# A change to a kernel

A Trainium2 kernel in raw Bass. Each change is traced through the code before it is run; then its result is given, and at the end why.

## The inputs

From the reference program:

~~~python
D_MODEL = 1024
BATCH = 1
SEQ = 256
DEPTH = 2
GRID_W = 64
CTX_LEN = 256
HEAD_DIM = 64
N_HEADS_A = 8
N_KV_A = 2
N_HEADS_B = 8
N_KV_B = 2
N_HEADS_N = 8
BRANCH_WIDTH = 8 * HEAD_DIM
N_BRANCHES = 3
Q_BLOCK = 128
WINDOW = 128
NA_ROWS = 8
NA_COLS = 16
ROPE_THETA = 10000.0
N_EXPERTS = 16
N_GROUPS = 4
EXPERTS_PER_GROUP = N_EXPERTS // N_GROUPS
TOP_K = 2
D_FF_EXPERT = 512
EPS = 1e-6
NEG_INF = -1e30
ATTN_SCALE = HEAD_DIM ** -0.5
IN_SPLITS = (N_HEADS_A * HEAD_DIM, N_KV_A * HEAD_DIM, N_KV_A * HEAD_DIM,
             N_HEADS_B * HEAD_DIM, N_KV_B * HEAD_DIM, N_KV_B * HEAD_DIM,
             N_HEADS_N * HEAD_DIM, N_HEADS_N * HEAD_DIM, N_HEADS_N * HEAD_DIM,
             N_BRANCHES * D_MODEL)
IN_COLS = sum(IN_SPLITS)
IN_OFFSETS = tuple(int(o) for o in np.cumsum(IN_SPLITS)[:-1])
kernel_name = 'hybrid_dit_parallel_attn_moe'
_drawn_inputs = setup_inputs
def setup_inputs(seed: int = 0) -> dict:
    key = jax.random.key(seed)
    ks = jax.random.split(key, 24)
    def nrm(k, shape, s):
        return jax.random.normal(k, shape, jnp.float32) * s
    return {
        'x': nrm(ks[0], (BATCH, SEQ, D_MODEL), 1.0),
        'c': nrm(ks[1], (BATCH, D_MODEL), 1.0),
        'ctx': nrm(ks[2], (BATCH, CTX_LEN, D_MODEL), 1.0),
        'c_ctx': nrm(ks[3], (D_MODEL,), 1.0),
        'w_mod': nrm(ks[4], (DEPTH, D_MODEL, 6 * D_MODEL), 0.5 * D_MODEL ** -0.5),
        'b_mod': nrm(ks[5], (DEPTH, 6 * D_MODEL), 0.02),
        'norm1': 1.0 + nrm(ks[6], (DEPTH, D_MODEL), 0.1),
        'norm2': 1.0 + nrm(ks[7], (DEPTH, D_MODEL), 0.1),
        'w_in': nrm(ks[8], (DEPTH, D_MODEL, IN_COLS), D_MODEL ** -0.5),
        'q_norm_a': 1.0 + nrm(ks[9], (DEPTH, HEAD_DIM), 0.1),
        'k_norm_a': 1.0 + nrm(ks[10], (DEPTH, HEAD_DIM), 0.1),
        'sink_b': nrm(ks[11], (DEPTH, N_HEADS_B), 1.0),
        'rpb_n': nrm(ks[12], (DEPTH, N_HEADS_N, 2 * NA_ROWS - 1, 2 * NA_COLS - 1), 0.5),
        'w_branch': nrm(ks[13], (DEPTH, N_BRANCHES, BRANCH_WIDTH, D_MODEL), BRANCH_WIDTH ** -0.5),
        'w_out': nrm(ks[14], (DEPTH, D_MODEL, D_MODEL), D_MODEL ** -0.5),
        'w_router': nrm(ks[15], (D_MODEL, N_EXPERTS), D_MODEL ** -0.5),
        'router_bias': nrm(ks[16], (N_EXPERTS,), 0.01),
        'w_e_gate': nrm(ks[17], (DEPTH, N_EXPERTS, D_MODEL, D_FF_EXPERT), D_MODEL ** -0.5),
        'w_e_up': nrm(ks[18], (DEPTH, N_EXPERTS, D_MODEL, D_FF_EXPERT), D_MODEL ** -0.5),
        'w_e_down': nrm(ks[19], (DEPTH, N_EXPERTS, D_FF_EXPERT, D_MODEL), D_FF_EXPERT ** -0.5),
        'final_norm': 1.0 + nrm(ks[20], (D_MODEL,), 0.1),
    }
def setup_inputs(seed=0):
    import zlib
    import numpy as np
    out = dict(_drawn_inputs(seed))
    spreads = {}
    factors = {'q_norm_a': 5.666, 'k_norm_a': 3.109, 'sink_b': 8.0}
    for name, (base, spread) in spreads.items():
        noise = np.random.default_rng([zlib.crc32(name.encode()), seed]).standard_normal(out[name].shape)
        drawn = base * np.exp(spread * noise) if base else spread * noise
        out[name] = jnp.asarray(drawn.astype(out[name].dtype))
    for name, factor in factors.items():
        out[name] = (out[name] * factor).astype(out[name].dtype)
    return out
~~~

## The kernel

This version passes the check below. Parts that the changes do not touch are left out, as marked.

~~~python
from contextlib import ExitStack
import concourse.bass as bass
from concourse import mybir
F32 = mybir.dt.float32
F16 = mybir.dt.float16
BF16 = mybir.dt.bfloat16
I32 = mybir.dt.int32
ALU = mybir.AluOpType
ACT = mybir.ActivationFunctionType
AX = mybir.AxisListType.X
P = 128
D = 1024
KD = D // P
L = 2
SEQ, CTX = 256, 256
NT = (SEQ + CTX) // P
NLAT = SEQ // P
DH = 64
H = 8
NB = 3
BW = H * DH
GRID_W = 64
CW = 512
NE = 16
NBIAS = 4
NPROB = 6
HALF = P // 2
HEAVY = (7, 2)
NG = 4
DFF = 512
CAP = P
PASS = NE * CAP
NMOD = 6 * D // CW
RING = (0, 1, 3, 4, 2, 5)
FIRST = 4
FIRST_ORDER = (0, 2, 1, 3)
LATE = NMOD - FIRST
VEC = 3 * 2 * KD
SLOTS = 6
UNIT = KD * CW
EPS = 1e-6
NEG = -1e30
A, B, N = range(NB)
Q_COL = (0, 768, 1536)
KV_COL = (512, 1280)
KN_COL, VN_COL, GATE_COL = 2048, 2560, 3072
T_IDENT = 0
T_ROPEC = T_IDENT + P
T_ROPES = T_ROPEC + NLAT * DH
T_IOTA = T_ROPES + NLAT * DH
T_RANK = T_IOTA + P
T_EBASE = T_RANK + NE
T_EPS = T_EBASE + NE
T_COLS = T_EPS + 1
M_BAND = 0
M_COLWIN = M_BAND + NLAT * CW
M_COLS = M_COLWIN + SEQ
H_PRE = 0
H_ONE = H_PRE + P
H_TOK = H_ONE + P
H_COLS = H_TOK + NT
def queries(l):
    return range(NT if l == 0 else NLAT)
def proj_units(l):
    nq = len(queries(l))
    return [("kvab", NT), ("qa", nq), ("qb", nq), ("kn", NT), ("vn", NT), ("qn", nq)]
def proj_jobs(l):
    return [(u, t) for u, n in proj_units(l) for t in range(n)]
def att_pairs(l):
    return [(b, t, j) for b in range(NB) for t in queries(l) for j in range(H // 2)]
def head(b, j, side):
    return 2 * j + side if b == N else 4 * side + j
NAT = [sum(sum(u != "vn" for u, _ in proj_jobs(x)) for x in range(l + 1)) for l in range(L)]
def biased(b, t):
    return b == B or (b == N and t < NLAT)
def merge_jobs(l):
    return [(n, half, t) for n in range(NB) for half in range(2) for t in queries(l)]
def half_mods(l):
    if l == 0:
        return [(0, j, s) for j in range(FIRST, NMOD) for s in range(2)] + [(1, j, s) for j in range(FIRST) for s in range(2)]
    return [(1, j, 0) for j in range(FIRST, NMOD)]
def late_mods(l):
    steps = {}
    for i, (lm, j, _) in enumerate(half_mods(l)):
        steps.setdefault((lm, j), []).append(i)
    return [(lm, j, i[0], i[-1]) for (lm, j), i in steps.items()]
def stored(l, j):
    return LATE * l + j - FIRST
def before(jobs, l):
    return sum(len(jobs(x)) for x in range(l))
def full_rows(l, q):
    if q < 2:
        return True
    return q % 2 == 0 if l == 0 else q < 2 + HEAVY[l]
def first_row(l, q):
    return sum(CAP if full_rows(l, i) else HALF for i in range(q))
def fulls(n):
    return sum(full_rows(*divmod(i, NE)) for i in range(n))
def y_stores(l, q):
    return sum(1 if full_rows(*divmod(i, NE)) else 2 for i in range(NE * l + q + 1) if i % 2 == q % 2)
def stored_before(l, q):
    return y_stores(l, q) - (1 if full_rows(l, q) else 2)
def out_jobs(l):
    return [(t, half) for t in queries(l) for half in range(2)]
# ... lines 105 to 120 left out
    sections, landed, held, place = [], {}, {}, []
    total, last, done = [0] * SLOTS, [None] * SLOTS, [-SLOTS] * SLOTS
# ... lines 123 to 140 left out
def build(nc, t_in, out):
    x, c, ctx_in, c_ctx = t_in["x"], t_in["c"], t_in["ctx"], t_in["c_ctx"]
    sections, landed, held, place = plan_units()
    mod_d = nc.dram_tensor("mod_d", [L, 2, 6 * D], F32, kind="Internal").ap()
    hs_d = [nc.dram_tensor(f"hs_d{l}", [first_row(l, NE) + (NT - 1) * PASS, D], F32, kind="Internal").ap() for l in range(L)]
    h2_d = [nc.dram_tensor(f"h2_d{l}", [len(queries(l)) * P, D], F32, kind="Internal").ap() for l in range(L)]
    y_d = [nc.dram_tensor(f"y_d{l}", [first_row(l, NE) + (NT - 1) * PASS, D], F32, kind="Internal").ap() for l in range(L)]
    with ExitStack() as es:
        def sb(name, shape, dt=F32):
            return es.enter_context(nc.sbuf_tensor(name + "_sb", shape, dt))
        def sem(name):
            return es.enter_context(nc.semaphore(name))
        ring = sb("ring", [P, SLOTS, KD, CW])
        X = sb("X", [P, NT, D])
        HT = sb("HT", [P, KD, NT * P])
        QR = sb("QR", [P, NB * 4 * NT * P])
        KR = sb("KR", [P, 6 * D])
        MB = sb("MB", [P, 4 * D])
        WK = sb("WK", [P, 2 * D])
# ... lines 160 to 168 left out
        rstd = sb("rstd", [P, NT])
# ... lines 170 to 172 left out
        cT = sb("cT", [P, KD, 2])
# ... lines 174 to 188 left out
        unit = sb("unit", [P, 3])
# ... lines 190 to 192 left out
        bank = [es.enter_context(nc.psum_tensor(f"bank{i}", [P, CW], F32)) for i in range(8)]
        ident = tab[:, T_IDENT:T_IDENT + P]
        WR = [ring[:, s] for s in range(SLOTS)]
# ... lines 196 to 201 left out
        Y = KR[:, 0:4096].rearrange("p (t n) -> p t n", t=NT)
# ... lines 203 to 221 left out
        hn = [WK[:, D * i:D * i + D] for i in range(2)]
        PT = [WK[:, 1024 + 512 * i:1536 + 512 * i].rearrange("p (k q) -> p k q", k=4) for i in range(2)]
# ... lines 224 to 227 left out
        def bias_row(l, j):
            if j < NMOD - 2:
                return MB[0:2, D + CW * (j - FIRST):D + CW * (j - FIRST) + CW]
            return QR[0:2, CW * (j - NMOD + 2):CW * (j - NMOD + 2) + CW]
        def mod_out(l, j):
            return KR[0:2, 5 * D + CW * (j % 2):5 * D + CW * (j % 2) + CW]
        norm_row = KR[0:2, 4 * D:5 * D]
        vec_rows = KR[0:VEC, 0:P]
        diag = [WK[:, P * i:P * i + P] for i in range(2)]
        acc = [MB[:, CW * i:CW * i + CW] for i in range(2)] + [WK[:, D + CW * i:D + CW * i + CW] for i in range(2)]
        c_raw = HT[:, 0, 0:2 * KD].rearrange("p (s k) -> p s k", s=2)
        h2n = [QR[:, D * t:D * t + D] for t in range(NT)]
# ... lines 240 to 256 left out
        acc_used = sem("acc_used")
        gq_in = sem("gq_in")
        vec_in = sem("vec_in")
        vec_tr = sem("vec_tr")
        vec_ready = sem("vec_ready")
        mod_col = sem("mod_col")
        h_mod = sem("h_mod")
        cT_ready = sem("cT_ready")
        mod_mm = sem("mod_mm")
        mod_row = sem("mod_row")
# ... lines 267 to 271 left out
        dve_step = sem("dve_step")
        hn_ready = sem("hn_ready")
        h_tr = sem("h_tr")
        h_copied = sem("h_copied")
# ... lines 276 to 331 left out
        def releases(key):
            if key[0] == "mod":
                _, l, j = key
                if l == 0 and j < FIRST:
                    return mod_mm, FIRST_ORDER.index(j) + 1
                phase = 1 if l and j >= FIRST else 0
                return acc_ready, before(half_mods, phase) + 1 + next(
                    end for *block, first, end in late_mods(phase) if block == [l, j])
# ... lines 340 to 359 left out
        def _(eng):
# ... lines 361 to 373 left out
            def load(key, slot, prev):
# ... lines 375 to 385 left out
                for cols, src in source(key):
                    src = src.rearrange("(p k) n -> p k n" if key[0] == "mod" else "(k p) n -> p k n", p=P)
                    eng.dma_start(WR[slot][:, :, cols], src).then_inc(w_in_slot[slot], 16)
            def expert_source(l, e, j):
                w = t_in[("w_e_gate", "w_e_up", "w_e_down")[j]]
                w = w[l, e] if isinstance(e, int) else w[l, bass.ds(e, 1)].rearrange("o k n -> (o k) n")
                return w.rearrange("(k p) n -> p k n", p=P)
            def load_expert(l, q, e, j):
                slot = place[l][3 * (q % 2) + j]
                if q < 2:
                    eng.wait_ge(*releases(held[l, slot][0]))
                else:
                    n = NE * l + q - 1
                    eng.wait_ge((eg_mm, eu_mm, ed_mm)[j], n * (2 if j == 2 else 1))
                dst = wdown[slot] if j == 2 else WR[slot]
                eng.dma_start(dst, expert_source(l, e, j)).then_inc(w_in_slot[slot], 16)
            def load_bias(l, n):
                t, h = divmod(n, H)
                for half in range(2):
                    r = 2 * t + half
                    dst = bias[n % NBIAS][GRID_W * half:GRID_W * half + GRID_W].rearrange("c (i k) -> c i k", i=4)
                    eng.dma_start(dst, t_in["rpb"][l, h, 7 - r:11 - r].rearrange("i c k -> c i k"))\
                        .then_inc(bias_in[n % NBIAS], 16)
            def load_biases(l):
                pairs = att_pairs(l)
                first = before(att_pairs, l) + pairs.index((N, 0, 0))
                eng.wait_ge(nat_copied, NAT[l])
                for n in range(NLAT * H):
                    if n >= NBIAS:
                        eng.wait_ge(nm_ready, 2 * first + n - NBIAS + 1)
                    load_bias(l, n)
# ... lines 417 to 455 left out
        def _(eng):
            dma = eng.dma_start
            def load_bmod(l, dst, first, done):
                n = dst.shape[-1]
                dma(dst, t_in["b_mod"][l, CW * first:CW * first + n].unsqueeze(0).broadcast_to([2, n])).then_inc(done, 16)
            def load_norm(l, done):
                dma(norm_row, t_in["norm2"][l].unsqueeze(0).broadcast_to([2, D])).then_inc(done, 16)
            def store_mod(l, j):
                eng.wait_ge(mod_row, stored(l, j) + 1)
                dma(mod_d[l, :, CW * j:CW * j + CW], mod_out(l, j)).then_inc(mod_store[stored(l, j) % 4], 16)
            def mod_stored(l):
                for i in range(4):
                    eng.wait_ge(mod_store[i], 4 * LATE * (l + 1))
            def load_modb(l, first):
                for s in range(2):
                    for a, part in ((0, first + 1), (1, first)):
                        dma(modb[:, s, a], mod_d[l, s, part * D:(part + 1) * D].unsqueeze(0).broadcast_to([P, D]))\
                            .then_inc(modb_in, 16)
# ... lines 474 to 484 left out
            def load_gout(l, part):
                for s in range(2):
                    dma(gout[:, s], mod_d[l, s, part * D:(part + 1) * D].unsqueeze(0).broadcast_to([P, D]))\
                        .then_inc(gout_in, 16)
            for l in range(L):
# ... lines 490 to 530 left out
                def load_rows(q):
                    n = NE * l + q
                    rows = CAP if full_rows(l, q) else HALF
                    if q >= 2:
                        eng.wait_ge(hg_tr, n if q == 2 else n - 1)
                    dma(hg[q % 2][0:rows], hs_d[l][first_row(l, q):first_row(l, q) + rows]).then_inc(hg_in[q % 2], 16)
                load_rows(2)
                for q in range(NE):
# ... lines 539 to 545 left out
                    else:
                        for half in range(2):
                            rows = slice(first_row(l, q), first_row(l, q) + HALF)
                            dma(y_d[l][rows, CW * half:CW * half + CW],
                                yd[q % 2][HALF * half:HALF * half + HALF, 0:CW]).then_inc(y_out[q % 2], 16)
                for i in range(2):
                    eng.wait_ge(y_out[i], 16 * y_stores(l, NE - 2 + i))
                def gather_outputs(table):
                    for t in range(nq):
                        for k in range(2):
                            eng.indirect_dma_start(ygat[t][k], None, table,
                                                   bass.IndirectOffsetOnAxis(ap=slot_i[:, k, t:t + 1], axis=0))\
                                .then_inc(ygat_in[t], 16)
# ... lines 559 to 579 left out
            for t in range(NLAT):
                eng.wait_ge(hn_ready, NT * 3 + NLAT + t + 1)
                dma(out[0, P * t:P * t + P], hn[t % 2]).then_inc(out_store, 16)
            eng.wait_ge(out_store, 16 * NLAT)
        @block.scalar
        def _(eng):
# ... lines 586 to 591 left out
            eng.wait_ge(c_in, 32)
            act(cT[:, :, :].rearrange("p k s -> p s k"), c_raw, ACT.Silu).then_inc(cT_ready, 1)
            eng.wait_ge(x_in, 16 * NLAT)
            n_norm = 0
            def norm_root(t, squares):
                nonlocal n_norm
                act(squares[t], X[:, t], ACT.Square, accum_out=ssq[:, t:t + 1]).then_inc(sq_done, 1)
                n_norm += 1
                eng.wait_ge(sq_done, n_norm)
                act(rms[:, t:t + 1], ssq[:, t:t + 1], ACT.Sqrt, bias=tab[:, T_EPS:T_EPS + 1], scale=1.0 / D)\
                    .then_inc(rms_done, 1)
            def copy_h(n, t):
                eng.wait_ge(h_tr, n + 1)
                for g in range(2):
                    src = bank[4 + 2 * (t % 2) + g][:, :].rearrange("p (k q) -> p k q", k=4)
                    act(HT[:, 4 * g:4 * g + 4, P * t:P * t + P], src, ACT.Copy).then_inc(h_copied, 1)
            def modulate_h(n, t):
                eng.wait_ge(h_tr, n + 1)
                strm = t // NLAT
                for k in range(KD):
                    src = bank[4 + 2 * (t % 2) + k // 4][:, P * (k % 4):P * (k % 4) + P]
                    ins = act(HT[:, k, P * t:P * t + P], src, ACT.Identity, bias=modc[:, 1, 0, strm, k:k + 1],
                              scale=modc[:, 1, 1, strm, k:k + 1])
                    if k % 4 == 3:
                        ins.then_inc(h_copied, 1)
            n_sq = 0
            n_nat = 0
            n_v = 0
            for l in range(L):
                nq = len(queries(l))
                if l == 0:
                    eng.wait_ge(tab_in, 16)
                    for s in range(2):
                        if s:
                            slot, count = landed["mod", 0, FIRST_ORDER[0]]
                            eng.wait_ge(w_in_slot[slot], count)
                            for t in range(NLAT):
                                eng.dma_start(X[:, NLAT + t], ctx_in[0, P * t:P * t + P]).then_inc(ctx_in_x, 16)
                            for t in range(NLAT):
                                copy_h(t, t)
                            eng.wait_ge(ctx_in_x, 16 * NLAT)
                        for t in range(NLAT):
                            norm_root(NLAT * s + t, junk[0])
                    for t in range(NLAT, NT):
                        copy_h(t, t)
                else:
                    eng.wait_ge(mod_col, 2 * FIRST)
                    for t in range(NT):
                        eng.wait_ge(x_moe, t + 1)
# ... lines 641 to 644 left out
                if l:
                    for i in range(4):
                        eng.wait_ge(mod_store[i], 4 * LATE)
                jobs = proj_jobs(l)
                late = []
                def copy_nat(u, t):
                    nonlocal n_nat
                    eng.wait_ge(nat_tr, n_nat + 1)
                    src = bank[4 + n_nat % 2][:, :].rearrange("p (j q) -> p j q", j=4)
                    cols = slice(P * t, P * t + P)
                    if u == "kvab":
                        dst = KR[:, 0:1024].rearrange("p (j n) -> p j n", j=2)[:, :, cols]
                        act(dst, src[:, 0:2], ACT.Copy).then_inc(nat_copied, 1)
                    else:
                        dst = kT[N] if u == "kn" else qT["abn".index(u[1])]
                        act(dst[:, :, cols], src, ACT.Copy).then_inc(nat_copied, 1)
                    n_nat += 1
# ... lines 662 to 744 left out
                def copy_hgT(q):
                    n = NE * l + q
                    eng.wait_ge(hg_tr, n + 1)
                    if n >= 2:
                        eng.wait_ge(eu_mm, n - 1)
                    if full_rows(l, q):
                        for g in range(2):
                            src = bank[6 + g][:, :].rearrange("p (k q) -> p k q", k=4)
                            act(hgT[q % 2][:, 4 * g:4 * g + 4], src, ACT.Copy).then_inc(hgT_copied, 1)
                    else:
                        src = bank[6][:, :].rearrange("p (k q) -> p k q", k=KD)
                        act(hgT[q % 2][:, :, 0:HALF], src, ACT.Copy).then_inc(hgT_copied, 1)
                def silu(q):
                    n = NE * l + q
                    eng.wait_ge(eg_mm, n + 1)
                    if n:
                        eng.wait_ge(ea_ready, n)
                    if full_rows(l, q):
                        act(esg, bank[0][:, :], ACT.Silu).then_inc(silu_done, 1)
                    else:
                        act(esg[0:HALF], bank[0][HALF:P, :], ACT.Silu).then_inc(silu_done, 1)
                def store_hi(q):
                    n = NE * l + q
                    if full_rows(l, q):
                        eng.wait_ge(ed_mm, 2 * n + 2)
                        if n >= 2:
                            eng.wait_ge(y_out[q % 2], 16 * stored_before(l, q))
                        act(yd[q % 2][:, CW:D], bank[5][:, :], ACT.Copy).then_inc(yd_hi, 1)
# ... lines 773 to 798 left out
        def _(eng):
            tt, ts, stt = eng.tensor_tensor, eng.tensor_scalar, eng.scalar_tensor_tensor
            steps = [0]
            def link(ins):
                ins.then_inc(dve_step, 1)
                steps[0] += 1
                eng.wait_ge(dve_step, steps[0])
            def finish_row(j, row):
                part, half = divmod(j, 2)
                if part == 4:
                    link(row)
                    stt(mod_out(0, j), mod_out(0, j), 1.0, norm_row[:, CW * half:CW * half + CW], ALU.add, ALU.mult)\
                        .then_inc(mod_row, 1)
                else:
                    row.then_inc(mod_row, 1)
            def columns_of(l, j, sums):
                part, half = divmod(j, 2)
                both = [P, 2, KD // 2]
                at = 2 * KD * (l + 1) + KD * part + KD // 2 * half
                dst = modc[:, l, part, :, KD // 2 * half:KD // 2 * (half + 1)]
                b = vec[:, at:at + KD // 2].unsqueeze(1).broadcast_to(both)
                made = tt(dst, sums[:, 0:KD].rearrange("p (c s) -> p s c", s=2), b, ALU.add)
                if part:
                    link(made)
                    at = KD * l + KD // 2 * half
                    gain = vec[:, at:at + KD // 2].unsqueeze(1).broadcast_to(both)
                    made = stt(dst, dst, 1.0, gain, ALU.add, ALU.mult)
                made.then_inc(mod_col, 1)
            def modulated_in_place(strm, ks):
                eng.wait_ge(h_copied, 2 * NLAT * (strm + 1))
                for k in ks:
                    h = HT[:, k, NLAT * P * strm:NLAT * P * (strm + 1)]
                    ts(h, h, modc[:, 0, 1, strm, k:k + 1], modc[:, 0, 0, strm, k:k + 1], ALU.mult, ALU.add)\
                        .then_inc(h_mod, 1)
            def half_mod(l, i):
                lm, j, strm = half_mods(l)[i]
                n = before(half_mods, l) + i
                slot, count = landed["mod", lm, j]
                eng.wait_ge(w_in_slot[slot], count)
                if n >= 4:
                    eng.wait_ge(acc_used, n // 2 - 1)
                a = acc[n % 4]
                link(ts(a, WR[slot][:, 0], cT[:, 0, strm:strm + 1], None, ALU.mult))
                for k in range(1, KD - 1):
                    link(stt(a, WR[slot][:, k], cT[:, k, strm:strm + 1], a, ALU.mult, ALU.add))
                stt(a, WR[slot][:, KD - 1], cT[:, KD - 1, strm:strm + 1], a, ALU.mult, ALU.add).then_inc(acc_ready, 1)
            def late_rows(l, m):
                lm, j, first, end = late_mods(l)[m]
                if m == 0:
                    eng.wait_ge(late_in[l][0], 32)
                if j == NMOD - 2:
                    eng.wait_ge(late_in[l][1], 16)
                pair = (before(half_mods, l) + end) // 2
                eng.wait_ge(acc_used, pair + 1)
                if j < FIRST:
                    columns_of(lm, j, bank[6 + pair % 2])
                    return
                if j >= FIRST + 2:
                    last_use = stored(lm, j - 2)
                    eng.wait_ge(mod_store[last_use % 4], 16 * (last_use // 4 + 1))
                sums = [bank[6 + pair % 2][HALF * side:HALF * side + 2, :] for side in range(2)]
                row = mod_out(lm, j)
                if first < end:
                    link(tt(row, sums[1], bias_row(lm, j), ALU.add))
                    finish_row(j, tt(row, row, sums[0], ALU.add))
                else:
                    finish_row(j, tt(row, sums[end % 2], bias_row(lm, j), ALU.add))
            n_hn = 0
            n_norm = 0
            def inverse_root(t):
                nonlocal n_norm
                n_norm += 1
                eng.wait_ge(rms_done, n_norm)
                link(eng.reciprocal(rstd[:, t:t + 1], rms[:, t:t + 1]))
            def modulated(t, dst):
                nonlocal n_hn
                s = 0 if t < NLAT else 1
                inverse_root(t)
                if n_hn >= 2:
                    eng.wait_ge(h_tr, n_hn - 1)
                link(stt(dst, X[:, t], rstd[:, t:t + 1], modb[:, s, 0], ALU.mult, ALU.mult))
                tt(dst, dst, modb[:, s, 1], ALU.add).then_inc(hn_ready, 1)
                n_hn += 1
            def scaled(t):
                nonlocal n_hn
                inverse_root(t)
                if n_hn >= 2:
                    eng.wait_ge(h_tr, n_hn - 1)
                ts(diag[t % 2], ident, rstd[:, t:t + 1], None, ALU.mult).then_inc(hn_ready, 1)
                n_hn += 1
            n_hsq, n_nat = 0, 0
            eng.wait_ge(vec_tr, 1)
            eng.tensor_copy(vec[:, :], bank[4][:, 0:VEC]).then_inc(vec_ready, 1)
            eng.wait_ge(vec_ready, 1)
            for strm in range(2):
                for t in range(NLAT):
                    scaled(NLAT * strm + t)
                for i in range(2 * strm, 2 * strm + 2):
                    eng.wait_ge(mod_mm, i + 1)
                    columns_of(0, FIRST_ORDER[i], bank[FIRST_ORDER[i]])
                eng.wait_ge(mod_col, 2 * strm + 2)
                modulated_in_place(0, range(KD // 2 * strm, KD // 2 * (strm + 1)))
            modulated_in_place(1, range(KD))
            for l in range(L):
                nq = len(queries(l))
                eng.wait_ge(gq_in, 32 * (l + 1))
                def heads(v, k):
                    return v.rearrange("p (h d) -> p h d", h=k)
                def normed(pb, k, gain, scale_in_root):
# ... lines 908 to 910 left out
                    if scale_in_root:
                        ts(hss[:, 0:k], hss[:, 0:k], DH * EPS, None, ALU.add).then_inc(hms_done, 1)
                    else:
                        ts(hss[:, 0:k], hss[:, 0:k], 1.0 / DH, EPS, ALU.mult, ALU.add).then_inc(hms_done, 1)
                    n_hsq += 1
                    eng.wait_ge(hrt_done, n_hsq)
# ... lines 917 to 933 left out
                def pair_view(v, source):
                    if source:
                        return v.rearrange("p (g j d) -> p g j d", g=2, j=4)
                    return v.rearrange("p (j g d) -> p g j d", g=2, j=4)
                def same_view(v, source):
                    return v
# ... lines 940 to 984 left out
                for s in range(M + 1):
                    if s < M:
# ... lines 987 to 991 left out
                        for side in range(2):
# ... lines 993 to 996 left out
                            if not biased(b, t):
                                eng.tensor_reduce(nm, bk[:, first:CW], AX, ALU.max, negate=True).then_inc(nm_ready, 1)
                                continue
                            dst, m1, m2 = probs[i], mx[:, i:i + 1], mx2[:, i:i + 1]
# ... lines 1001 to 1011 left out
                            link(eng.tensor_tensor_reduce(out=dst[:, k], in0=bk[:, k], in1=add, scale=1.0,
                                                          scalar=start, op0=ALU.add, op1=ALU.max, accum_out=m1))
                            ts(nm, m1, -1.0, None, ALU.mult).then_inc(nm_ready, 1)
                    d = s - 1
                    if 0 <= d < M:
# ... lines 1017 to 1034 left out
                for i, (n, half, t) in enumerate(merge_jobs(l)):
                    if i < halves:
                        half_mod(l, i)
                    if i >= 3 and i % 2:
                        for m in ends.get((i - 3) // 2, []):
                            late_rows(l, m)
                    i += before(merge_jobs, l)
                    eng.wait_ge(sig_ready, i + 1)
# ... lines 1043 to 1067 left out
                def bc(v, k):
                    return v.unsqueeze(2).broadcast_to([P, nq, k])
                R = [P, nq, NE]
# ... lines 1071 to 1088 left out
                def per_group(v):
                    return v.rearrange("p t g -> p (t g)").unsqueeze(2).broadcast_to([P, nq * NG, NG])
# ... lines 1091 to 1102 left out
                def per_expert(v):
                    return v.unsqueeze(1).broadcast_to(R)
# ... lines 1105 to 1171 left out
                def gated(q):
                    n = NE * l + q
                    eng.wait_ge(silu_done, n + 1)
                    eng.wait_ge(eu_mm, n + 1)
                    if n:
                        eng.wait_ge(ea_tr, n)
                    if full_rows(l, q):
                        tt(ea, esg, bank[1][:, :], ALU.mult).then_inc(ea_ready, 1)
                    else:
                        tt(ea[0:HALF], esg[0:HALF], bank[0][0:HALF, :], ALU.mult).then_inc(ea_ready, 1)
                def store_lo(q):
                    n = NE * l + q
                    eng.wait_ge(ed_mm, 2 * n + (1 if full_rows(l, q) else 2))
                    if n >= 2:
                        eng.wait_ge(y_out[q % 2], 16 * stored_before(l, q))
                    eng.tensor_copy(yd[q % 2][:, 0:CW], bank[4][:, :]).then_inc(yd_lo, 1)
                def copy_eaT(q):
                    n = NE * l + q
                    rows = P if full_rows(l, q) else HALF
                    eng.wait_ge(ea_tr, n + 1)
                    eng.tensor_copy(eaT[:, :, 0:rows], bank[2][:, 0:4 * rows].rearrange("p (k q) -> p k q", k=4))\
                        .then_inc(eaT_copied, 1)
# ... lines 1194 to 1202 left out
                with eng.If(most > CAP):
# ... lines 1204 to 1206 left out
                    with eng.Fori(0, NT - 1) as r:
                        ts(posm[:, 0:nq], posm[:, 0:nq], -float(CAP), None, ALU.add).then_inc(q["step"], 1)
                        with eng.Fori(0, NE) as e:
                            n = r * NE + e
# ... lines 1211 to 1226 left out
                def add_experts(t):
                    eng.wait_ge(ygat_in[t], 32 * (l + 1))
                    y0, y1 = ygat[t]
                    link(ts(y0, y0, r_w[:, t, 0:1], None, ALU.mult))
                    link(stt(y0, y1, r_w[:, t, 1:2], y0, ALU.mult, ALU.add))
                    link(tt(y0, y0, gout[:, 0 if t < NLAT else 1], ALU.mult))
                    tt(X[:, t], X[:, t], y0, ALU.add).then_inc(x_moe, 1)
                    eng.wait_ge(x_moe, NT * l + t + 1)
# ... lines 1235 to 1244 left out
            for t in range(NLAT):
                inverse_root(t)
                stt(hn[t], X[:, t], rstd[:, t:t + 1], modb[:, 0, 0], ALU.mult, ALU.mult).then_inc(hn_ready, 1)
        @block.tensor
        def _(eng):
            mm = eng.matmul
            def arrived(key):
                slot, n = landed[key]
                eng.wait_ge(w_in_slot[slot], n)
                return slot
            eng.wait_ge(cT_ready, 1)
            n_h = 0
            def transposes(src, dst, count):
                for k in range(count):
                    ins = mm(dst[:, P * k:P * k + P], src[:, P * k:P * k + P], ident,
                             start=True, stop=True, is_transpose=True)
                return ins
            def transpose_x(t):
                nonlocal n_h
                eng.wait_ge(hn_ready, n_h + 1)
                if n_h >= 2 and t >= 2:
                    eng.wait_ge(h_copied, 2 * (n_h - 1))
                for k in range(KD):
                    ins = mm(bank[4 + 2 * (t % 2) + k // 4][:, P * (k % 4):P * (k % 4) + P], X[:, t, P * k:P * k + P],
                             diag[t % 2], start=True, stop=True)
                ins.then_inc(h_tr, 1)
                n_h += 1
            def transpose_h(t, src):
                nonlocal n_h
                eng.wait_ge(hn_ready, n_h + 1)
                if n_h >= 2 and t >= 2:
                    eng.wait_ge(h_copied, 2 * (n_h - 1))
                for g in range(2):
                    ins = transposes(src[t % len(src)][:, CW * g:CW * g + CW], bank[4 + 2 * (t % 2) + g], 4)
                ins.then_inc(h_tr, 1)
                n_h += 1
            def modulation(j):
                slot = arrived(("mod", 0, j))
                for c in range(KD // 2):
                    for k in range(KD):
                        ins = mm(bank[j][:, 2 * c:2 * c + 2], WR[slot][:, k, P * c:P * c + P], cT[:, k, :],
                                 start=(k == 0), stop=(k == KD - 1))
                ins.then_inc(mod_mm, 1)
            eng.wait_ge(tab_in, 16)
            eng.wait_ge(vec_in, 48)
            mm(bank[4][:, 0:VEC], vec_rows, ident[0:VEC, 0:VEC], start=True, stop=True, is_transpose=True).then_inc(vec_tr, 1)
            modulation(FIRST_ORDER[0])
            eng.wait_ge(vec_ready, 1)
            transpose_x(0)
            transpose_x(1)
            modulation(FIRST_ORDER[1])
            modulation(FIRST_ORDER[2])
            transpose_x(2)
            transpose_x(3)
            modulation(FIRST_ORDER[3])
            n_nat, n_v, n_all_att = 0, 0, 0
            for l in range(L):
                nq = len(queries(l))
# ... lines 1303 to 1308 left out
                def transpose_nat(u):
                    nonlocal n_nat
                    eng.wait_ge(nat_ready, n_nat + 1)
                    if n_nat - n_nat0 >= 2:
                        eng.wait_ge(nat_copied, n_nat - 1)
                    transposes(nat[n_nat % 2], bank[4 + n_nat % 2], 2 if u == "kvab" else 4).then_inc(nat_tr, 1)
                    n_nat += 1
                for j, (u, t) in enumerate(jobs):
                    slot = arrived((u, l))
                    if j < NT:
                        if l and j == 1:
                            transpose_x(1)
                        if l and j == 2:
                            transpose_x(2)
                            transpose_x(3)
                        if l == 0 and t == 0:
                            eng.wait_ge(mod_col, FIRST)
                    if j >= 4:
                        past = jobs[:j - 3]
# ... lines 1328 to 1331 left out
                    for k in range(KD):
                        if l == 0 and j < NT:
                            eng.wait_ge(h_mod, KD * (t // NLAT) + k + 1)
                        if l and j < NT and k % 4 == 0:
                            eng.wait_ge(h_copied, 2 * (NT * 2 + t) + k // 4 + 1)
                        ins = mm(bank[j % 4][:, :], HT[:, k, P * t:P * t + P], WR[slot][:, k],
                                 start=(k == 0), stop=(k == KD - 1))
                    ins.then_inc(proj_mm, 1)
                    if j >= 2 and jobs[j - 2][0] != "vn":
                        transpose_nat(jobs[j - 2][0])
                for u, _ in jobs[-2:]:
# ... lines 1343 to 1349 left out
                for s in range(M + 3):
                    if s < M:
# ... lines 1352 to 1356 left out
                        for side in range(2):
                            part = slice(DH * side, DH * side + DH)
                            mm(sbank[(2 * p + side) % 4][:, w], qT[b][part, j, P * t:P * t + P],
                               kT[b][part, j if b == N else 0, w], start=True, stop=True).then_inc(qk_mm, 1)
                    d = s - 3
                    if 0 <= d < M:
# ... lines 1363 to 1391 left out
                def row_sums(pair):
                    n = before(half_mods, l) + 2 * pair
                    dst = bank[6 + n // 2 % 2]
                    eng.wait_ge(acc_ready, n + 2)
                    if pair >= 2:
                        done = [j < FIRST for _, j, _, end in late_mods(l) if end // 2 <= pair - 2]
                        eng.wait_ge(mod_row, LATE * l + done.count(False))
                        if done.count(True):
                            eng.wait_ge(mod_col, FIRST + done.count(True))
                    if half_mods(l)[2 * pair][1] < FIRST:
                        for side in range(2):
                            for c in range(KD // 2):
                                ins = mm(dst[:, 2 * c + side:2 * c + side + 1], acc[(n + side) % 4][:, P * c:P * c + P],
                                         unit[:, 1:2], start=True, stop=True)
                        ins.then_inc(acc_used, 1)
                        return
                    for side in range(2):
                        strm = half_mods(l)[2 * pair + side][2]
                        ins = mm(dst[HALF * side:HALF * side + 2, :], unit[:, 1 - strm:3 - strm],
                                 acc[(n + side) % 4], start=True, stop=True)
                    ins.then_inc(acc_used, 1)
                halves = len(half_mods(l))
                for i, (n, half, t) in enumerate(merge_jobs(l)):
# ... lines 1415 to 1424 left out
                                 wdown[wb][:, k, CW * half:CW * half + CW], start=(k == 0), stop=(k == 3))
                    ins.then_inc(branch_mm, 1)
                    done = i - before(merge_jobs, l)
                    if done >= 2 and done % 2 == 0 and done <= halves:
                        row_sums(done // 2 - 1)
                if halves == len(merge_jobs(l)):
                    row_sums(halves // 2 - 1)
                for t in range(nq):
                    eng.wait_ge(merged, before(merge_jobs, l) + len(merge_jobs(l)) - nq + t + 1)
                    if t == 1:
                        eng.wait_ge(mod_row, LATE * (l + 1))
                        eng.wait_ge(mod_col, 2 * FIRST)
                    if t >= 2:
                        eng.wait_ge(y_copied, 2 * (NT * l + t - 1))
                    for g in range(2):
                        ins = transposes(Y[:, t, CW * g:CW * g + CW], bank[4 + 2 * (t % 2) + g], 4)
                    ins.then_inc(y_tr, 1)
                def router(t):
                    eng.wait_ge(h_copied, 2 * (NT * (2 * l + 1) + t + 1))
                    for k in range(KD):
                        ins = mm(bank[3][:, NE * t:NE * t + NE], HT[:, k, P * t:P * t + P], wr[:, k],
                                 start=(k == 0), stop=(k == KD - 1))
                    return ins
# ... lines 1448 to 1476 left out
                def copies(n):
                    return n + fulls(n)
                def rows_of(src, q, dst, count):
                    if full_rows(l, q):
                        return transposes(src, dst, count)
                    for k in range(count):
                        ins = mm(dst[:, HALF * k:HALF * k + HALF], src[0:HALF, P * k:P * k + P],
                                 ident[0:HALF, 0:HALF], start=True, stop=True, is_transpose=True)
                    return ins
# ... lines 1486 to 1504 left out
                def weights(q, j):
                    slot = place[l][3 * (q % 2) + j]
                    eng.wait_ge(w_in_slot[slot], base[slot] + 16 * (q // 2 + 1))
                    return slot
# ... lines 1509 to 1556 left out
                def transpose_a(q):
                    n = NE * l + q
                    eng.wait_ge(ea_ready, n + 1)
                    if n:
                        eng.wait_ge(eaT_copied, n)
                    rows_of(ea, q, bank[2], 4).then_inc(ea_tr, 1)
# ... lines 1563 to 1604 left out
def tables():
# ... lines 1606 to 1625 left out
    masks[:, M_COLWIN:M_COLWIN + SEQ] = np.tile(win, (1, 4))
# ... lines 1627 to 1635 left out
def kernel(**inputs):
# ... lines 1637 to 1645 left out
    t_in = {k: nc.dram_tensor(k, v.shape, mybir.dt.from_np(v.dtype), kind="ExternalInput").ap()
            for k, v in arrays.items()}
    out = nc.dram_tensor("out", (1, SEQ, D), F32, kind="ExternalOutput").ap()
# ... lines 1649 to 1651 left out
~~~

## The check

Each version is built for the chip and then run in the instruction-level simulator with its race detector on. The run must end, and the outputs must be finite and agree with the reference within bounds. A version can fail by a data race, a semaphore race, a deadlock, NaN or inf, wrong values, a read of memory that it has not written, or a refusal by the build. The simulator fills memory that was never written with NaN and refuses most reads of bytes that still belong to an earlier tile.

## Change 1, to the kernel above

~~~diff
--- before.py
+++ after.py
@@ -77,7 +77,8 @@
     return [(n, half, t) for n in range(NB) for half in range(2) for t in queries(l)]
 def half_mods(l):
     if l == 0:
-        return [(0, j, s) for j in range(FIRST, NMOD) for s in range(2)] + [(1, j, s) for j in range(FIRST) for s in range(2)]
+        blocks = [(0, j) for j in range(FIRST, NMOD - 2)] + [(1, j) for j in range(FIRST)] + [(0, NMOD - 2), (0, NMOD - 1)]
+        return [(lm, j, s) for lm, j in blocks for s in range(2)]
     return [(1, j, 0) for j in range(FIRST, NMOD)]
 def late_mods(l):
     steps = {}
@@ -230,10 +231,11 @@
                 return MB[0:2, D + CW * (j - FIRST):D + CW * (j - FIRST) + CW]
             return QR[0:2, CW * (j - NMOD + 2):CW * (j - NMOD + 2) + CW]
         def mod_out(l, j):
+            if j < FIRST:
+                return MB[0:2, D + CW * j:D + CW * j + CW] if l else KR[0:2, D + CW * j:D + CW * j + CW]
             return KR[0:2, 5 * D + CW * (j % 2):5 * D + CW * (j % 2) + CW]
         norm_row = KR[0:2, 4 * D:5 * D]
         vec_rows = KR[0:VEC, 0:P]
-        diag = [WK[:, P * i:P * i + P] for i in range(2)]
         acc = [MB[:, CW * i:CW * i + CW] for i in range(2)] + [WK[:, D + CW * i:D + CW * i + CW] for i in range(2)]
         c_raw = HT[:, 0, 0:2 * KD].rearrange("p (s k) -> p s k", s=2)
         h2n = [QR[:, D * t:D * t + D] for t in range(NT)]
@@ -259,6 +261,8 @@
         vec_in = sem("vec_in")
         vec_tr = sem("vec_tr")
         vec_ready = sem("vec_ready")
+        raw_row = sem("raw_row")
+        row_tr = sem("row_tr")
         mod_col = sem("mod_col")
         h_mod = sem("h_mod")
         cT_ready = sem("cT_ready")
@@ -333,7 +337,7 @@
             if key[0] == "mod":
                 _, l, j = key
                 if l == 0 and j < FIRST:
-                    return mod_mm, FIRST_ORDER.index(j) + 1
+                    return mod_mm, 2 * (FIRST_ORDER.index(j) + 1)
                 phase = 1 if l and j >= FIRST else 0
                 return acc_ready, before(half_mods, phase) + 1 + next(
                     end for *block, first, end in late_mods(phase) if block == [l, j])
@@ -623,12 +627,12 @@
                     eng.wait_ge(tab_in, 16)
                     for s in range(2):
                         if s:
-                            slot, count = landed["mod", 0, FIRST_ORDER[0]]
+                            for t in range(NLAT):
+                                copy_h(t, t)
+                            slot, count = landed["kvab", 0]
                             eng.wait_ge(w_in_slot[slot], count)
                             for t in range(NLAT):
                                 eng.dma_start(X[:, NLAT + t], ctx_in[0, P * t:P * t + P]).then_inc(ctx_in_x, 16)
-                            for t in range(NLAT):
-                                copy_h(t, t)
                             eng.wait_ge(ctx_in_x, 16 * NLAT)
                         for t in range(NLAT):
                             norm_root(NLAT * s + t, junk[0])
@@ -811,8 +815,12 @@
                         .then_inc(mod_row, 1)
                 else:
                     row.then_inc(mod_row, 1)
+            def raw(l, j, sums):
+                link(eng.tensor_copy(mod_out(l, j), sums[HALF:HALF + 2, :]))
+                tt(mod_out(l, j), mod_out(l, j), sums[0:2, :], ALU.add).then_inc(raw_row, 1)
             def columns_of(l, j, sums):
                 part, half = divmod(j, 2)
+                eng.wait_ge(row_tr, (FIRST + j if l else FIRST_ORDER.index(j)) + 1)
                 both = [P, 2, KD // 2]
                 at = 2 * KD * (l + 1) + KD * part + KD // 2 * half
                 dst = modc[:, l, part, :, KD // 2 * half:KD // 2 * (half + 1)]
@@ -851,7 +859,8 @@
                 pair = (before(half_mods, l) + end) // 2
                 eng.wait_ge(acc_used, pair + 1)
                 if j < FIRST:
-                    columns_of(lm, j, bank[6 + pair % 2])
+                    eng.wait_ge(mod_row, FIRST)
+                    raw(lm, j, bank[6 + pair % 2])
                     return
                 if j >= FIRST + 2:
                     last_use = stored(lm, j - 2)
@@ -884,20 +893,28 @@
                 inverse_root(t)
                 if n_hn >= 2:
                     eng.wait_ge(h_tr, n_hn - 1)
-                ts(diag[t % 2], ident, rstd[:, t:t + 1], None, ALU.mult).then_inc(hn_ready, 1)
+                ts(hn[t % 2], X[:, t], rstd[:, t:t + 1], None, ALU.mult).then_inc(hn_ready, 1)
                 n_hn += 1
             n_hsq, n_nat = 0, 0
             eng.wait_ge(vec_tr, 1)
             eng.tensor_copy(vec[:, :], bank[4][:, 0:VEC]).then_inc(vec_ready, 1)
             eng.wait_ge(vec_ready, 1)
-            for strm in range(2):
-                for t in range(NLAT):
-                    scaled(NLAT * strm + t)
-                for i in range(2 * strm, 2 * strm + 2):
-                    eng.wait_ge(mod_mm, i + 1)
-                    columns_of(0, FIRST_ORDER[i], bank[FIRST_ORDER[i]])
-                eng.wait_ge(mod_col, 2 * strm + 2)
-                modulated_in_place(0, range(KD // 2 * strm, KD // 2 * (strm + 1)))
+            for i, j in enumerate(FIRST_ORDER):
+                eng.wait_ge(mod_mm, 2 * (i + 1))
+                raw(0, j, bank[j])
+                if i == 0:
+                    for t in range(NLAT):
+                        scaled(t)
+                else:
+                    columns_of(0, FIRST_ORDER[i - 1], bank[FIRST_ORDER[i - 1]])
+                if i == 2:
+                    eng.wait_ge(mod_col, 2)
+                    modulated_in_place(0, range(KD // 2))
+            columns_of(0, FIRST_ORDER[-1], bank[FIRST_ORDER[-1]])
+            eng.wait_ge(mod_col, FIRST)
+            modulated_in_place(0, range(KD // 2, KD))
+            for t in range(NLAT, NT):
+                scaled(t)
             modulated_in_place(1, range(KD))
             for l in range(L):
                 nq = len(queries(l))
@@ -1036,6 +1053,9 @@
                     if i < halves:
                         half_mod(l, i)
                     if i >= 3 and i % 2:
+                        if l == 0 and 0 <= (i - 5) // 2 - LATE + 2 < FIRST:
+                            j = (i - 5) // 2 - LATE + 2
+                            columns_of(1, j, bank[4 + j % 2])
                         for m in ends.get((i - 3) // 2, []):
                             late_rows(l, m)
                     i += before(merge_jobs, l)
@@ -1260,15 +1280,7 @@
                              start=True, stop=True, is_transpose=True)
                 return ins
             def transpose_x(t):
-                nonlocal n_h
-                eng.wait_ge(hn_ready, n_h + 1)
-                if n_h >= 2 and t >= 2:
-                    eng.wait_ge(h_copied, 2 * (n_h - 1))
-                for k in range(KD):
-                    ins = mm(bank[4 + 2 * (t % 2) + k // 4][:, P * (k % 4):P * (k % 4) + P], X[:, t, P * k:P * k + P],
-                             diag[t % 2], start=True, stop=True)
-                ins.then_inc(h_tr, 1)
-                n_h += 1
+                transpose_h(t, hn)
             def transpose_h(t, src):
                 nonlocal n_h
                 eng.wait_ge(hn_ready, n_h + 1)
@@ -1280,23 +1292,31 @@
                 n_h += 1
             def modulation(j):
                 slot = arrived(("mod", 0, j))
+                for k in range(KD // 2):
+                    for side in range(2):
+                        ins = mm(bank[j][HALF * side:HALF * side + 2, :], cT[:, KD // 2 * side + k, :],
+                                 WR[slot][:, KD // 2 * side + k], start=(k == 0), stop=(k == KD // 2 - 1))
+                        if k == KD // 2 - 1:
+                            ins.then_inc(mod_mm, 1)
+            def transpose_row(l, j, dst):
+                n = FIRST + j if l else FIRST_ORDER.index(j)
+                eng.wait_ge(raw_row, n + 1)
                 for c in range(KD // 2):
-                    for k in range(KD):
-                        ins = mm(bank[j][:, 2 * c:2 * c + 2], WR[slot][:, k, P * c:P * c + P], cT[:, k, :],
-                                 start=(k == 0), stop=(k == KD - 1))
-                ins.then_inc(mod_mm, 1)
+                    ins = mm(dst[:, 2 * c:2 * c + 2], mod_out(l, j)[:, P * c:P * c + P], ident[0:2, 0:2],
+                             start=True, stop=True, is_transpose=True)
+                ins.then_inc(row_tr, 1)
             eng.wait_ge(tab_in, 16)
             eng.wait_ge(vec_in, 48)
             mm(bank[4][:, 0:VEC], vec_rows, ident[0:VEC, 0:VEC], start=True, stop=True, is_transpose=True).then_inc(vec_tr, 1)
-            modulation(FIRST_ORDER[0])
-            eng.wait_ge(vec_ready, 1)
-            transpose_x(0)
-            transpose_x(1)
-            modulation(FIRST_ORDER[1])
-            modulation(FIRST_ORDER[2])
-            transpose_x(2)
-            transpose_x(3)
-            modulation(FIRST_ORDER[3])
+            for i, j in enumerate(FIRST_ORDER):
+                modulation(j)
+                if i == 0:
+                    eng.wait_ge(vec_ready, 1)
+                    transpose_x(0)
+                    transpose_x(1)
+                else:
+                    transpose_row(0, FIRST_ORDER[i - 1], bank[FIRST_ORDER[i - 1]])
+            transpose_row(0, FIRST_ORDER[-1], bank[FIRST_ORDER[-1]])
             n_nat, n_v, n_all_att = 0, 0, 0
             for l in range(L):
                 nq = len(queries(l))
@@ -1316,11 +1336,6 @@
                 for j, (u, t) in enumerate(jobs):
                     slot = arrived((u, l))
                     if j < NT:
-                        if l and j == 1:
-                            transpose_x(1)
-                        if l and j == 2:
-                            transpose_x(2)
-                            transpose_x(3)
                         if l == 0 and t == 0:
                             eng.wait_ge(mod_col, FIRST)
                     if j >= 4:
@@ -1336,6 +1351,11 @@
                             eng.wait_ge(h_copied, 2 * (NT * 2 + t) + k // 4 + 1)
                         ins = mm(bank[j % 4][:, :], HT[:, k, P * t:P * t + P], WR[slot][:, k],
                                  start=(k == 0), stop=(k == KD - 1))
+                        if k == KD // 2 and l == 0 and j == 1:
+                            transpose_x(2)
+                            transpose_x(3)
+                        if k == KD // 2 and l and j < NT - 1:
+                            transpose_x(j + 1)
                     ins.then_inc(proj_mm, 1)
                     if j >= 2 and jobs[j - 2][0] != "vn":
                         transpose_nat(jobs[j - 2][0])
@@ -1397,14 +1417,7 @@
                         done = [j < FIRST for _, j, _, end in late_mods(l) if end // 2 <= pair - 2]
                         eng.wait_ge(mod_row, LATE * l + done.count(False))
                         if done.count(True):
-                            eng.wait_ge(mod_col, FIRST + done.count(True))
-                    if half_mods(l)[2 * pair][1] < FIRST:
-                        for side in range(2):
-                            for c in range(KD // 2):
-                                ins = mm(dst[:, 2 * c + side:2 * c + side + 1], acc[(n + side) % 4][:, P * c:P * c + P],
-                                         unit[:, 1:2], start=True, stop=True)
-                        ins.then_inc(acc_used, 1)
-                        return
+                            eng.wait_ge(raw_row, FIRST + done.count(True))
                     for side in range(2):
                         strm = half_mods(l)[2 * pair + side][2]
                         ins = mm(dst[HALF * side:HALF * side + 2, :], unit[:, 1 - strm:3 - strm],
@@ -1425,6 +1438,11 @@
                                  wdown[wb][:, k, CW * half:CW * half + CW], start=(k == 0), stop=(k == 3))
                     ins.then_inc(branch_mm, 1)
                     done = i - before(merge_jobs, l)
+                    j = (done - 4) // 2 - LATE + 2
+                    if l == 0 and done % 2 == 0 and 0 <= j < FIRST:
+                        if j >= 2:
+                            eng.wait_ge(mod_col, FIRST + j - 1)
+                        transpose_row(1, j, bank[4 + j % 2])
                     if done >= 2 and done % 2 == 0 and done <= halves:
                         row_sums(done // 2 - 1)
                 if halves == len(merge_jobs(l)):
~~~

### Trace

1. Hunks in order.
- `half_mods(0)`: the block order becomes (0,4..9), (1,0..3), (0,10), (0,11), still 24 halves. Pairs 0–5 are layer 0 rows, pairs 6–9 are (1,j), pairs 10–11 are (0,10) and (0,11).
- `mod_out`: for j<4 it gives `KR[0:2, 1024+512j..]` (l=0) or `MB[0:2, 1024+512j..]` (l=1). `diag` is removed.
- New semaphores `raw_row` and `row_tr`.
- `releases`: the `mod_mm` count is doubled.
- ScalarE: `copy_h(0,1)` moves first, and the ctx DMA now waits for the `kvab` slot.
- VectorE `raw`: copies PSUM partitions 64:66 into `mod_out`, then adds partitions 0:2. `columns_of` waits on `row_tr`.
- `late_rows`: for j<4 it waits `mod_row >= 4`, then calls `raw`.
- `scaled` writes `hn[t % 2]`, and the VectorE prologue is reordered.
- Merge loop on VectorE: `columns_of(1, j, bank[4 + j % 2])`.
- TensorE: `transpose_x` becomes `transpose_h(t, hn)`, `modulation` writes rows, `transpose_row` is new, and the prologue is reordered.
- The `transpose_x` calls move inside the k loop of the projection.
- `row_sums` waits on `raw_row`, and its column branch is removed.
- Merge loop on TensorE: `transpose_row(1, j, bank[4 + j % 2])`.

2. `modulation(j)`. Two groups interleave in `bank[j]`, at partitions 0:2 and 64:66, each with `start=(k == 0)`. Does the second start clear the first group's bits? The Trainium skill, "PSUM — Partial Sum Buffer", states that the clear covers only the written quadrants and that groups in different quadrants of one bank are independent; these are quadrants 0 and 2. lhsT `cT[:, k, :]` is [128,2], rhs is [128,512], and out is [2,512]. `mod_mm` rises by 2 per block, matching `2 * (i + 1)` on VectorE and in `releases`.

3. `raw`. The `tensor_copy` reads PSUM and writes SBUF, and `link` orders it before the add. The add has one PSUM input, `sums[0:2, :]`, and one SBUF input, both at partition 0. For l=0 the bytes are KR columns 1024–3071, clear of `vec_rows` (0:128), `norm_row` (4096:5120) and the late `mod_out` (5120+). The copy writes them before any read.

4. Prologue order, FIRST_ORDER = (0,2,1,3).
- TensorE: mod0, tx0, tx1, mod2, tr0, mod1, tr2, mod3, tr1, tr3.
- VectorE: raw0, scaled 0 and 1, raw2, col0, raw1, col2, in-place(0, 0..3), raw3, col1, col3, in-place(0, 4..7), scaled 2 and 3, in-place(1).
- tr0 writes `bank[0]` after `raw_row >= 1`, which is the last read of the rows there. col0 waits `row_tr >= 1`, col2 waits 2, col1 waits 3, col3 waits 4.
- `mod_col >= 2` covers blocks 0 and 2, that is part 0 half 0 and part 1 half 0, which k=0..3 need.
- in-place(0) waits `h_copied >= 4`, met by ScalarE's `copy_h(0,1)` after tx0 and tx1. raw3 comes after it, and tr1 needs only `raw_row >= 3`. No cycle forms.
- The transpose gives column 2c+s, which `"p (c s) -> p s c"` reads.

5. tx2 and tx3 inside job j=1 at k=4, layer 0. They wait `hn_ready >= 3, 4` and `h_copied >= 2, 4`. VectorE reaches scaled(2) after in-place(0, 4..7), which needs `row_tr >= 4`, already issued. `rms_done >= 3` needs the ctx DMA, which needs the `kvab` slot that job 0 also waited for. scaled(2) waits `h_tr >= 1` before overwriting `hn[0]`, and scaled(3) waits `h_tr >= 2`. Jobs 0 and 1 wait `h_mod` up to 8, supplied by stream 0. Job 2 waits 9 and up, after `h_copied >= 8`. The transposes write banks 4–7 while the open group is in bank 1. The chain resolves.

6. KR reuse after the prologue. `copy_nat` writes KR only after `nat_tr`, which TensorE raises after tr3 in program order. The Trainium skill, "TensorE: Matmul & The Clock Gate", says matmuls complete in program order, so the reads of `mod_out(0, j)` are covered for those writes. Some of the other KR views are left out.

7. Layer 1 transposes. tx(j+1) sits in job j at k=4. Job t waits `h_copied >= 2*(8+t)+1`, and tx(t) was issued in job t−1. tx2 waits `h_copied >= 2*(n_h-1)` for the copy of tile 0. tx3 is issued in job 2, before that job's `transpose_nat` into bank 4. Job 3 at k=0 waits for the first half of tile 3, and its `transpose_nat` writes bank 5. Bank 4 and 5 hold tile 2, and job 2's own `h_copied` waits cover their copy. Tile 3 uses banks 6 and 7. In layer 0, job 2's `h_mod >= 9` follows `h_copied >= 8`. These banks are ordered.

8. `mod_out(1, j)` aliases `bias_row(0, j+4)`, both at MB columns 1024+512j. raw(1,j) waits `mod_row >= 4`. Increments come in the order of blocks 4, 5, 6, 7, so count 4 covers the reads of bias rows 4–7, exactly the four ranges overwritten. `finish_row` increments once per block, from the last instruction. Bias rows 8 and 9 lie at columns 3072+, untouched, and rows 10 and 11 are in QR. `stored(0, j) = j − 4` still matches the `mod_row` order 4..11, since the (1,j) blocks do not increment it.

9. Merge loop indices, LATE = 12 − 4 = 8, 24 jobs.
- VectorE: late_rows for pair p runs at i = 2p+3, so raw(1,0..3) runs at i = 15, 17, 19, 21. For `columns_of`, j = (i−5)//2 − 6 gives i=17→0, 19→1, 21→2, 23→3.
- TensorE: j = (done−4)//2 − 6 gives done=16→0, 18→1, 20→2, 22→3. `row_sums(p)` runs at done = 2p+2, so pair 6 is at 14.
- tr(1,0) at done 16 waits `raw_row >= 5` (VectorE i=15). That needs `acc_used >= 7` from done 14 and TensorE jobs up to 14. col(1,0) at i=17 waits `row_tr >= 5`. No cycle.
- tr(1,2) reuses bank 4 after `mod_col >= 5`, col(1,0); tr(1,3) reuses bank 5 after `mod_col >= 6`.
- Pair 10 is at i=23 with `row_sums(10)` at done 22. Pair 11 follows the loop through `row_sums(11)`; the VectorE tail that handles it is left out.

10. Bank 6/7 reuse in `row_sums`. Pair 8 counts blocks with end//2 ≤ 6: six False and one True, so it waits `mod_row >= 6` and `raw_row >= 5`, covering raw(1,0)'s read of bank 6. At done 18 that is already met. Pair 10 waits `raw_row >= 7`, and pair 11 waits 8 (VectorE i=21). Pair 11 counts six False. For pairs 6–9 the halves have strm 0 and 1, so side 0 puts row 0 at partitions 0:2 and side 1 puts row 1 at 64:66; raw adds them, as `late_rows` does.

11. Banks 4 and 5 in the merge phase. Do the merge matmuls or the last attention reads use them? The bank lines of that loop are left out. Afterwards the Y transposes at t=0 write banks 4 and 5, while `mod_col >= 2 * FIRST` is waited only at t==1. col(1,3) reads bank 5 at VectorE i=23, but t=0 waits `merged >= 24 − 4 + 1 = 21`, reached at the end of job i=20.

12. Following that gap. col(1,2) reads bank 4 at i=21 and col(1,3) reads bank 5 at i=23, both after increment 21 if `merged` counts one per job, as the wait's formula implies. What else precedes t=0 on TensorE? tr(1,3) waits `raw_row >= 8`, raised at i=21 after col(1,2), whose first add is linked (part 1), so bank 4 is covered. For bank 5: `row_sums(11)` waits `acc_ready >= 24`, from `half_mod(0, 23)`, which is issued at i=23 before col(1,3). It also waits `mod_row >= 6` and `raw_row >= 8`, both earlier. No printed wait puts col(1,3)'s read of `bank[5]` before the g=1 transposes of t=0, which overwrite columns 0:128 of it. In the old code the columns were read from banks 6 and 7, which t==1 guards.

13. Weighing. Steps 2–10 close. Step 12 finds a TensorE write to `bank[5]` at t=0 with no semaphore path from VectorE's read in `columns_of(1, 3, bank[5])`; the guarding wait comes one trip late. VectorE will usually read early, but the pair is unordered on the printed lines. The forecast is a data race on PSUM bank 5.

Verdict before the run: it fails with a data race (chance of passing: 17 in 100).

### Result

The version failed with a data race.

~~~text
PsumBankConflict: PSUM bank conflict (core 0): PE WRITE(bank5) and the earlier DVE READ(bank5) both use PSUM bank 5, partitions 0-31, and nothing orders them: the earlier instruction is DVE instruction #789 and engine PE is only synchronized with DVE instructions through #788.
Prior Instruction I-4499 : DVE TensorTensor wait:S[row_tr]>=8 out=[dt.float32@modc_sb_set+52:[[64, 128], [8, 2], [1, 4]]] in=[dt.float32@bank5_set:[[512, 128], [1, 2], [2, 4]], dt.float32@vec_sb_set+44:[[48, 128], [0, 2], [1, 4]]] op=AluOpType.add  update:S[dve_step]++1
Current Instruction I-7977 :  PE Matmult out=[dt.float32@bank5_set:[[512, 128], [1, 128]]] in=[dt.float32@tab_sb_set:[[545, 128], [1, 128]], dt.float32@KR_sb_set+512:[[6144, 128], [1, 128]]] start_tensor_calc=True stop_tensor_calc=True is_transpose=True tile_size=(128, 128) tile_position=(0, 0) 
~~~

## Trying a fix

Step 12 found this fault. DVE #789 waits `row_tr` at 8, reads bank5 and writes `modc` at 52: the add of `columns_of(1, 3, bank[5])`. PE writes bank5 from `KR` at 512: t=0, g=1. `mod_col` at 8 must be awaited before t=0, not t=1.

~~~diff
--- before.py
+++ after.py
@@ -1450,7 +1450,8 @@
                 for t in range(nq):
                     eng.wait_ge(merged, before(merge_jobs, l) + len(merge_jobs(l)) - nq + t + 1)
+                    if t == 0:
+                        eng.wait_ge(mod_col, 2 * FIRST)
                     if t == 1:
                         eng.wait_ge(mod_row, LATE * (l + 1))
-                        eng.wait_ge(mod_col, 2 * FIRST)
                     if t >= 2:
                         eng.wait_ge(y_copied, 2 * (NT * l + t - 1))
~~~

The last `mod_col` increment follows the linked add that reads bank 5, so the wait at t=0 orders both Y transposes after it. VectorE needs only `row_tr` at 8, issued at done=22, so no cycle appears; in layer 1 the count is already 8. Banks 6 and 7 keep their `mod_row` wait at t=1. The remaining risk is a second race over `MB` or `KR` bytes in left-out lines. Chance of passing: 83 in 100.

The patched version passed the check.

The pass confirms that the wait at t=0 orders the read of bank 5 and that no deadlock or second race shows in the checker; the patched version was not run on a chip. It cures the fault. It gives up the overlap of VectorE's read with the four bank 4 transposes, since a wait just ahead of g=1 would do. "VectorE needs only `row_tr` at 8" is false: `half_mod(0, 23)` first waits for its slot and `acc_used` at 10.

## Why change 1 failed

The Trainium skill, "PSUM — Partial Sum Buffer", gives the rule: two engines on one bank and quadrant need a semaphore between them. In the original kernel the read was of `bank[6 + pair % 2]`, which t=1 writes, so a wait under `if t == 1` sufficed. A chip is exposed too (not run): by that page an overlap raises `PSUM_COLLISION` and returns wrong reads, and a late read would take transposed `Y` into `modc`.

The trace in hindsight. The forecast before the change was right: steps 11 and 12 decided it. One detail in step 12 is too narrow: it has the g=1 transposes "overwrite columns 0:128", but the four of them cover columns 0:512, and the first alone covers 0:128. Step 11's count for `merged` rested on left-out lines, and step 13's "usually read early" was a guess. The pass of the patched version settles, for the checker, step 11's doubt about other users of banks 4 and 5 and step 9's unseen VectorE tail.

To carry over. When a change moves a PSUM read to another bank, find the next access to that bank and quadrant by another engine, here a TensorE write, and check that the wait covering the read comes before that access. A wait tied to a later loop trip may have been placed for the old bank, as it was here.
